# A change to a kernel

A Trainium2 kernel in Tile. Each change is traced through the code before it is run; then its result is given, and at the end why.

## The inputs

From the reference program:

~~~python
D_MODEL = 1024
BATCH = 1
SEQ = 512
DEPTH = 1
DEC_BATCH = 8
DEC_SEQ = 4
PAST_LEN = 2048
PAGE_SIZE = 128
MIX_W = D_MODEL
ATT_W = MIX_W // 2
HG_W = MIX_W - ATT_W
ATT_DH = 64
ATT_H = ATT_W // ATT_DH
DIL_PATTERNS = ((128, 1), (512, 4), (2048, 16))
MAX_WINDOW = 2048
Q_BLOCK = 128
HG_DK = 128
HG_H = HG_W // HG_DK
HG_DV = HG_W // HG_H
HG_CHUNK = 64
N_MEM = 256
X_H = 4
X_DH = 128
X_W = X_H * X_DH
D_FF = 2816
CONV_W = 3
EPS = 1e-6
IN_COLS = 3 * ATT_W + 4 * HG_W
IN_SPLITS = (ATT_W, 2 * ATT_W, 3 * ATT_W, 3 * ATT_W + HG_W, 3 * ATT_W + 2 * HG_W, 3 * ATT_W + 3 * HG_W)
kernel_name = 'hymba_hgrn2_dilated_decoder_step'
_drawn_inputs = setup_inputs
def setup_inputs(seed: int = 0) -> dict:
    key = jax.random.key(seed)
    ks = iter(jax.random.split(key, 40))
    nrm = lambda shape, scale=1.0: jax.random.normal(next(ks), shape, jnp.float32) * scale
    gain = lambda shape: 1.0 + 0.02 * jax.random.normal(next(ks), shape, jnp.float32)
    win_buf = min(MAX_WINDOW, PAST_LEN)
    return {
        'x_prompt': nrm((BATCH, SEQ, D_MODEL)),
        'x_sample': nrm((DEC_BATCH, DEC_SEQ, D_MODEL)),
        'cache_win_k': nrm((DEPTH, DEC_BATCH, win_buf, ATT_H, ATT_DH)),
        'cache_win_v': nrm((DEPTH, DEC_BATCH, win_buf, ATT_H, ATT_DH)),
        'state_hgrn': nrm((DEPTH, DEC_BATCH, HG_H, HG_DK, HG_DV), 0.1),
        'state_ffn_conv': nrm((DEPTH, DEC_BATCH, CONV_W - 1, D_FF)),
        'cache_mem_k': nrm((DEPTH, DEC_BATCH, N_MEM, X_H, X_DH)),
        'cache_mem_v': nrm((DEPTH, DEC_BATCH, N_MEM, X_H, X_DH)),
        'mem_prompt': nrm((BATCH, N_MEM, D_MODEL)),
        'hg_lb_logits': nrm((DEPTH + 1, HG_W)),
        'norm_mix': gain((DEPTH, D_MODEL)),
        'w_in': nrm((DEPTH, D_MODEL, IN_COLS), D_MODEL ** -0.5),
        'att_out_norm': gain((DEPTH, ATT_W)),
        'hg_out_norm': gain((DEPTH, HG_W)),
        'w_out': nrm((DEPTH, MIX_W, D_MODEL), MIX_W ** -0.5),
        'norm_cross': gain((DEPTH, D_MODEL)),
        'norm_mem': gain((DEPTH, D_MODEL)),
        'w_cq': nrm((DEPTH, D_MODEL, X_W), D_MODEL ** -0.5),
        'w_ck': nrm((DEPTH, D_MODEL, X_W), D_MODEL ** -0.5),
        'w_cv': nrm((DEPTH, D_MODEL, X_W), D_MODEL ** -0.5),
        'w_co': nrm((DEPTH, X_W, D_MODEL), X_W ** -0.5),
        'norm_ffn': gain((DEPTH, D_MODEL)),
        'w_gate': nrm((DEPTH, D_MODEL, D_FF), D_MODEL ** -0.5),
        'w_up': nrm((DEPTH, D_MODEL, D_FF), D_MODEL ** -0.5),
        'conv_w': nrm((DEPTH, CONV_W, D_FF), CONV_W ** -0.5),
        'conv_b': nrm((DEPTH, D_FF), 0.01),
        'w_down': nrm((DEPTH, D_FF, D_MODEL), D_FF ** -0.5),
        'norm_final': gain((D_MODEL,)),
    }
def setup_inputs(seed=0):
    import zlib
    import numpy as np
    out = dict(_drawn_inputs(seed))
    spreads = {}
    factors = {'att_out_norm': 4.812,
     'hg_out_norm': 8.0,
     'norm_cross': 8.0,
     'norm_mem': 2.866,
     'norm_ffn': 7.433,
     'conv_b': 34.638,
     'norm_final': 30.057}
    for name, (base, spread) in spreads.items():
        noise = np.random.default_rng([zlib.crc32(name.encode()), seed]).standard_normal(out[name].shape)
        drawn = base * np.exp(spread * noise) if base else spread * noise
        out[name] = __import__('jax').numpy.asarray(drawn.astype(out[name].dtype))
    for name, factor in factors.items():
        out[name] = (out[name] * factor).astype(out[name].dtype)
    return out
~~~

## The kernel

This version passes the check below. Parts that the changes do not touch are left out, as marked.

~~~python
import math
from contextlib import ExitStack
import numpy as np
import concourse.bass as bass
import concourse.tile as tile
from concourse import mybir
from concourse._compat import with_exitstack
F32 = mybir.dt.float32
F32R = mybir.dt.float32r
AF = mybir.ActivationFunctionType
ALU = mybir.AluOpType
AX = mybir.AxisListType
D = 1024
SEQ = 512
NB = 8
TS = 4
NS = NB * TS
N = SEQ + NS
KT = D // 128
# ... lines 20 to 35 left out
NR = len(ROWS)
HALF = NR // 2
QUART = NR // 4
AHEAD = 5
CUTS = ((0, 256), (256, 288))
CUT_A, CUT_B = slice(0, 256), slice(256, N)
PACE = (1, 1, 2)
# ... lines 43 to 48 stand in the diff
NCK = NR // 128
VEC_COLS = {}
CST_COLS = {}
def _span(table, name, n):
    at = sum(b - a for a, b in table.values())
    table[name] = (at, at + n)
for _n, _c in (("norm_mix", KT), ("norm_cross", KT), ("norm_mem", KT), ("norm_ffn", KT), ("norm_final", KT),
               ("att_out_norm", 4), ("hg_out_norm", 4), ("lb0", 4), ("lb1", 4), ("conv_w0", FT), ("conv_w1", FT),
               ("conv_w2", FT), ("conv_b", FT)):
    _span(VEC_COLS, _n, _c)
for _n, _c in (("ident", 128), ("ones", 128), ("blk64", 128), ("dist", 512), ("lnc", 512), ("dbias", NR + 2 * NS),
               ("mask_a", 96), ("mask_b", 96), ("mask_s", 96), ("batch", NB), ("h8", 8), ("h4", 4), ("sel8", 16),
               ("sel4", 16), ("sel32", 32), ("own", 2)):
    _span(CST_COLS, _n, _c)
NVEC = max(b for _, b in VEC_COLS.values())
NCST = max(b for _, b in CST_COLS.values())
# ... lines 65 to 71 left out
def _constants():
    c = np.zeros((128, NCST), np.float32)
    def put(name, a):
        lo, hi = CST_COLS[name]
# ... lines 76 to 80 left out
    dist = 384 + p[:, None] - np.arange(512)[None, :]
# ... lines 82 to 115 left out
class Sides:
    def __init__(self):
        self.live = []
    def add(self, gen):
        self.live.append(gen)
        return gen
    def pump(self):
        for g in list(self.live):
            if next(g, self) is self:
                self.live.remove(g)
    def drain(self, *gens):
        while any(g in self.live for g in gens):
# ... lines 128 to 134 stand in the diff
    act = ctx.enter_context(tc.tile_pool(name="act", bufs=1))
    wgt = ctx.enter_context(tc.tile_pool(name="wgt", bufs=1))
    strm_ctx = ExitStack()
    strm = strm_ctx.enter_context(tc.tile_pool(name="strm", bufs=1))
    psum = ctx.enter_context(tc.tile_pool(name="psum", bufs=1, space=bass.MemoryType.PSUM))
    ctx.enter_context(tc.manual_schedule())
    def A(name, shape=None, dt=F32):
        return act.tile(shape or [128, FW], dt, tag="a", name=name, bufs=NA)
    def R(name):
        return act.tile([128, FW], F32R, tag="a", name=name, bufs=NA)[:, :N]
    def small(name, n=1):
        return one.tile([128, n], F32, tag=f"small{n}", name=name, bufs=16)
    def PD(name):
        return psum.tile([128, 512], F32, tag="dense", name=name, bufs=2)
    def PX(name):
        return psum.tile([128, 512], F32, tag="aux", name=name, bufs=5)
    def PDEC(name):
# ... lines 152 to 164 stand in the diff
        sides.pump()
    def leave(dst, src, wait=4):
        def gen():
            for _ in range(wait):
                yield
            nc.sync.dma_start(dst, src)
        sides.add(gen())
    nc.scalar.preload_act_table_set(LN_SET)
    vec = one.tile([128, NVEC], F32, name="vec")
    cs = one.tile([128, NCST], F32, name="cs")
    eps = one.tile([128, 1], F32, name="eps")
    nc.gpsimd.memset(eps, EPS)
    def V(name, i=0):
        return vec[:, VEC_COLS[name][0] + i:VEC_COLS[name][0] + i + 1]
    def C(name):
# ... lines 180 to 189 stand in the diff
    for what, k0, k1 in FFN_ORDER:
        if what == "up":
            for j in range(k0, k1):
                specs += [w_up[j], w_gate[j]]
        else:
            if k1 == FT:
                resident.update(range(len(specs), len(specs) + KT))
            specs += [w_down[m][:, 128 * k0:128 * k1] for m in range(KT)]
    class Weights:
        def __init__(self):
            self.raw, self.hl, self.whole, self.i = {}, {}, {}, 0
        def load(self, i):
            if i < len(specs) and i not in self.raw and (i < 3 or i - 3 in self.hl):
                src = specs[i]
                if len(src.shape) == 2:
                    src = src.rearrange("p (k c) -> p k c", c=128)
                k = src.shape[1] * src.shape[2] // 128
                t = wgt.tile([128, 8, 128], F32, tag="wraw", name=f"wr{i}", bufs=3)
# ... lines 208 to 224 stand in the diff
                for hi, lo, k0, k1 in tiles:
                    n = k1 - k0
                    nc.scalar.copy(hi[:, :n, :], raw[:, k0:k1, :])
                    nc.vector.tensor_tensor(lo[:, :n, :], raw[:, k0:k1, :], hi[:, :n, :].bitcast(F32),
                                            op=ALU.subtract)
                    self.hl[i] += [(hi[:, j, :], lo[:, j, :]) for j in range(n)]
                self.whole[i] = tiles
        def take(self):
            self.load(self.i)
            self.split(self.i)
            return self.hl[self.i]
        def ahead(self):
            n = next(i for i in range(self.i, len(specs)) if i not in self.hl)
            for k in range(n + 1):
                self.load(k)
            self.split(n)
            for k in range(n, n + 4):
                self.load(k)
        def advance(self):
            for n in (1, 2, 3):
                self.load(self.i + n)
            self.split(self.i + 1)
            if self.i + 2 in resident:
                self.split(self.i + 2)
            self.i += 1
    ws = Weights()
    streams = []
    for g in range(2):
        for hf in range(2):
            for p in range(4):
                for qu in range(2):
                    k0 = HALF * hf + QUART * qu
# ... lines 257 to 266 left out
    for g in range(2):
        for c in range(2):
            for fh in range(2):
                streams.append((mv[4 * g:4 * g + 4, 128 * c:128 * c + 128, 256 * fh:256 * fh + 256]
                                .rearrange("b n d -> n b d"), 256))
    class Stream:
        def __init__(self):
            self.tiles, self.i, self.n = [], 0, 0
        def load(self):
            if self.n < len(streams):
                src, w = streams[self.n]
                t = strm.tile([128, 4, 256], F32, tag="st", name=f"st{self.n}", bufs=AHEAD)
                nc.sync.dma_start(t[:, :, :w], src)
                self.tiles.append(t)
                self.n += 1
        def take(self):
            self.load()
            t = self.tiles[self.i]
# ... lines 285 to 287 left out
    def passes(ps, w, xs, n0, n, order, between, first=True, last=True):
        for at, i in enumerate(order):
            (hi, lo), (xh, xl) = w[i], xs[i]
            for j, (a, b) in enumerate(((hi, xh), (hi, xl), (lo, xh))):
                nc.tensor.matmul(ps[:, :n], a, b[:, n0:n0 + n], start=(first and at == 0 and j == 0),
                                 stop=(last and at == len(order) - 1 and j == 2))
            if at == (len(order) + 1) // 2 - 1:
# ... lines 295 to 301 stand in the diff
                ws.advance()
            flush()
# ... lines 304 to 310 stand in the diff
        for c, cut in enumerate(cuts):
            half(w, xs, name, evac, cut, order, c == 0)
        if after is not None:
            pending.append(after)
    def dense_by_half(xs, count, name, evac, after=None, early=()):
        held = []
        for c, cut in enumerate(CUTS):
            for m in range(count):
                if c == 0:
                    held.append(ws.take())
                elif early and m in early:
                    ws.ahead()
                half(held[m], xs, f"{name}{m}", lambda ps, n0, n, m=m: evac(m, ps, n0, n), cut, None, c == 0)
                if after is not None:
                    pending.append(lambda m=m, c=c: after(m, c))
    def split_scaled(src, g, name):
        hi, lo = R(f"{name}h"), R(f"{name}l")
        nc.scalar.activation(hi, src, AF.Copy, scale=g)
        nc.vector.scalar_tensor_tensor(lo, src, g, hi.bitcast(F32), op0=ALU.mult, op1=ALU.subtract)
        return hi, lo
    def split_into(hl, src, g, c0, c1):
        hi, lo = (t[:, c0:c1] for t in hl)
        nc.scalar.activation(hi, src, AF.Copy, scale=g)
        nc.vector.scalar_tensor_tensor(lo, src, g, hi.bitcast(F32), op0=ALU.mult, op1=ALU.subtract)
    def split_plain(src, name):
        hi, lo = R(f"{name}h"), R(f"{name}l")
        nc.scalar.copy(hi, src)
        nc.vector.tensor_tensor(lo, src, hi.bitcast(F32), op=ALU.subtract)
        return hi, lo
    def rsqrt_rows(acc, c0, c1, mat, width, r, name):
        for n0, m in ((c0, c1 - c0),) if c1 - c0 <= 512 else CUTS:
            ps = PX(f"psr_{name}_{n0}")
            nc.tensor.matmul(ps[:, :m], mat, acc[:, n0:n0 + m], start=True, stop=True)
            yield
            nc.scalar.activation(r[:, n0:n0 + m], ps[:, :m], AF.Ln, bias=eps, scale=1.0 / width)
            nc.scalar.activation(r[:, n0:n0 + m], r[:, n0:n0 + m], AF.Exp, scale=-0.5)
    def at_once(gen):
        for _ in gen:
            pass
        yield from ()
    class SumSq:
        def __init__(self, name, adder=nc.vector):
            self.acc, self.name, self.adder, self.seen = A(f"acc_{name}"), name, adder, {}
        def add(self, src, n0=0):
            n = n0 + src.shape[1]
            i = self.seen[n0] = self.seen.get(n0, -1) + 1
            if i == 0:
                nc.scalar.activation(self.acc[:, n0:n], src, AF.Square)
            else:
# ... lines 360 to 439 stand in the diff
            proj_evac(out, scale, ps, n0, n)
        dense(xs, name, evac, after=(lambda: after(out)) if after else None)
        return out
    def by_token(src, name):
        ps = PX(f"pst_{name}")
        for c in range(4):
            nc.tensor.transpose(ps[:, 128 * c:128 * c + 128], src[:, 128 * c:128 * c + 128], C("ident"))
        return ps
    def by_token_s(src, out):
        nc.tensor.matmul(out, src[:, SEQ:N], C("ident"), start=True, stop=True)
    qbd = one.tile([128, NB, 4, 32], F32, tag="qbd", name="qbd_win", bufs=1)
    nc.gpsimd.memset(qbd, 0.0)
    knew = one.tile([128, 4, NS], F32, name="knew")
    vnew, vnew_in = one.tile([NS, 512], F32, name="vnew"), []
    dbias = C("dbias")
    def fill_qbd(p, q):
        for hh in range(2):
            rows = slice(64 * hh, 64 * hh + 64)
            at = 8 * p + 4 * hh
            nc.gpsimd.tensor_copy(qbd[rows, :, p, at:at + 4], q[rows, SEQ:N].rearrange("p (b t) -> p b t", t=TS))
    beats = [0]
    def pace():
        beats[0] += 1
        for _ in range(PACE[beats[0] % len(PACE)]):
# ... lines 464 to 543 left out
    def decode_finish(out):
# ... lines 545 to 562 left out
        sq, r = A("dsq"), A("dr")
# ... lines 564 to 573 left out
    def prompt_attention(p, q, k, v):
# ... lines 575 to 583 left out
        bias = [A(f"bias{p}{hh}") for hh in range(2)]
        for hh in range(2):
            nc.vector.scalar_tensor_tensor(bias[hh][:, :512], C("dist"), -(2.0 ** -(2 * p + hh + 1)), C("lnc"),
                                           op0=ALU.mult, op1=ALU.add)
# ... lines 588 to 618 left out
        def keep(qb):
            nk = 128 * qb + 128
            for hh in range(2):
# ... lines 622 to 624 left out
                else:
                    nc.scalar.copy(PT[qb, hh][:, :nk], T[qb, hh][:, :nk])
        def values(qb):
            for kt in range(qb + 1):
                sl = slice(128 * kt, 128 * kt + 128)
# ... lines 630 to 638 left out
            yield
        att, sq, r = A(f"att{p}"), A(f"asq{p}"), A(f"ar{p}")
        nc.scalar.copy(att[:, :SEQ], po)
        nc.scalar.activation(sq[:, :SEQ], po, AF.Square)
        yield
        yield
        yield from rsqrt_rows(sq, 0, SEQ, C("blk64"), 64, r, f"att{p}")
# ... lines 646 to 665 stand in the diff
        nc.scalar.activation(f[:, :N], f[:, :N], AF.Sigmoid)
# ... lines 667 to 672 stand in the diff
        nc.vector.scalar_tensor_tensor(q[:, :N], q[:, :N], 128.0 ** -0.5, sq_[:, :N], op0=ALU.mult, op1=ALU.mult)
        G = A(f"hG{h}")
        nc.gpsimd.memset(G[:, :N], 1.0)
        yield
        nc.vector.scalar_tensor_tensor(gt[:, :N], gt[:, :N], V("hg_out_norm", h), sg_[:, :N], op0=ALU.mult,
                                       op1=ALU.mult)
        bank_b = PX(f"psB{h}")
# ... lines 680 to 686 left out
        def diag_sample(lhs, rhs, slot):
            nc.tensor.matmul(bank_b[:NS, 384 + 32 * slot:416 + 32 * slot], lhs[:, SEQ:N], rhs[:, SEQ:N], start=True,
                             stop=True)
        def level_ops(w):
            n = N if w <= 2 else SEQ
            def half(t, i):
                return t[:, :n].rearrange("p (b s w) -> p b s w", s=2, w=w)[:, :, i, :]
            kq = A(f"kq{h}_{w}")
# ... lines 695 to 705 left out
        def level_products(w, kq):
# ... lines 707 to 709 left out
            elif w <= 16:
                if "a" not in bank:
                    bank["a"] = PX(f"psA{h}")
                diag_blocks(kq, kq, bank["a"], {4: 0, 8: 1, 16: 2}[w])
            elif w == 32:
                bank["l"] = PX(f"psL{h}")
                for c in range(4):
                    for j in (0, 64):
                        t0 = 128 * c + j
                        nc.tensor.matmul(bank["l"][j:j + 32, 128 * c + j + 32:128 * c + j + 64], kq[:, t0:t0 + 32],
                                         kq[:, t0 + 32:t0 + 64], start=True, stop=True)
            else:
                for c in range(4):
# ... lines 723 to 729 stand in the diff
        yield
        tmp, tmp2 = A(f"htm{h}"), A(f"htn{h}")
        v4 = lambda t: t[:, :384].rearrange("p (l c t) -> p l c t", l=3, c=4)
        m4 = lambda m: m.rearrange("p (l t) -> p l t", l=3)[:, :, None, :].to_broadcast([128, 3, 4, 32])
        sml = A(f"hsm{h}")
        ats = sml[:NS, 256:352]
        vs, ks = sml[:NS, 0:128], sml[:NS, 128:256]
        for i, w in enumerate(LEVELS):
            if w == 4:
                nc.vector.tensor_tensor(v4(tmp), v4(bank_b), m4(C("mask_b")), op=ALU.mult)
                nc.vector.tensor_tensor(ats, bank_b[:NS, 384:480], C("mask_s")[:NS, :], op=ALU.mult)
            if w == 32:
                nc.scalar.copy(vs, bank["a"][:NS, 384:512])
                nc.vector.tensor_tensor(v4(tmp2), v4(bank["a"]), m4(C("mask_a")), op=ALU.mult)
# ... lines 744 to 747 left out
            if w == 16:
                by_token_s(held["v"], bank["a"][:NS, 384:512])
            if i + 1 < len(LEVELS):
                kq = level_ops(LEVELS[i + 1])
            if w == 64:
                ftot, ftots = small(f"ftot{h}", 4), small(f"ftots{h}", 8)
                nc.vector.tensor_copy(ftot, f[:, 127:SEQ:128])
                nc.vector.tensor_copy(ftots, f[:, SEQ + 3:N:4])
# ... lines 756 to 819 left out
        nc.scalar.copy(o[:, :SEQ], po)
        pos = pin[:, 384:512]
        nc.tensor.matmul(pos[:, :NS], vs, ats[:, :32], start=True, stop=False)
        for i in range(2):
            nc.tensor.matmul(pos[:, :NS], inter[:, i, :], C("sel32"), start=False, stop=i == 1)
        yield
        nc.scalar.copy(o[:, SEQ:N], pos[:, :NS])
        for i in range(2):
            pu = PX(f"psu{h}{i}")
# ... lines 829 to 837 left out
    def hgrn_norm(h, o, gt):
        sq = A(f"hsq{h}")
        nc.scalar.activation(sq[:, :N], o[:, :N], AF.Square)
        nc.vector.tensor_tensor(o[:, :N], o[:, :N], gt[:, :N], op=ALU.mult)
        r = A(f"hr{h}")
        yield
        yield from rsqrt_rows(sq, 0, N, C("ones"), 128, r, f"hg{h}")
        nc.vector.tensor_tensor(o[:, :N], o[:, :N], r[:, :N], op=ALU.mult)
        mixed[4 + h] = split_plain(o[:, :N], f"om{h}")
    qT = []
    def project_q(p):
        qT.append(proj_in(f"q{p}", 64.0 ** -0.5, after=lambda q: fill_qbd(p, q)))
    mems, mem_acc = [], []
    def memory_in():
        acc = SumSq("mem")
        mem_acc.append(acc.acc)
        mraw = []
        for i in range(4):
# ... lines 856 to 858 left out
            mraw.append(m)
            yield
        for i in range(4):
            m, hi_lo = mraw[i], (R(f"mmh{i}"), R(f"mml{i}"))
            for a in range(2):
                cut = slice(256 * a, 256 * a + 256)
                split_into(hi_lo, m[:, cut], V("norm_mem", 2 * i + a), 256 * a, 256 * a + 256)
                mems.append(tuple(t[:, cut] for t in hi_lo))
                acc.add(m[:, cut])
                yield
    kT, prompts, hg = [], [], []
    def project_k(p):
        def after(k):
            leave(kT_out[128 * p:128 * p + 128, :], k[:, :N])
            nc.gpsimd.tensor_copy(knew[:, p, :], k[:, SEQ:N])
        kT.append(proj_in(f"k{p}", after=after))
    def project_v(p):
        def after(v):
            leave(vT_out[128 * p:128 * p + 128, :], v[:, :N])
            prompts.append(sides.add(prompt_attention(p, qT[p], kT[p], v)))
# ... lines 879 to 890 stand in the diff
        q = proj_in(f"hq{h}")
        proj_in(f"hg{h}", after=lambda gt: hg.append(sides.add(hgrn(h, f, q, gt, held))))
        proj_in(f"hv{h}", after=lambda v: held.update(v=v))
    decode = None
    for what, i in MIX_ORDER:
        if what == "h" and i == 3:
            mem_side = sides.add(memory_in())
        if what == "q":
            project_q(i)
            if i == 3:
                flush()
                decode = sides.add(decode_attention())
        elif what == "k":
            project_k(i)
        elif what == "v":
# ... lines 906 to 908 left out
    sides.drain(mem_side)
    r_mem = A("r_mem")
    r_tok = one.tile([128, 4], F32, name="r_tok")
    def mem_norm():
        ps = PX("psr_mem")
        nc.tensor.matmul(ps[:, :NMEM], C("ones"), mem_acc[0][:, :NMEM], start=True, stop=True)
# ... lines 915 to 917 left out
        for dst, src in ((r_mem[:, :NMEM], ps[:, :NMEM]), (r_tok, ps[:, NMEM:NMEM + 4])):
# ... lines 919 to 924 left out
    for h in range(XH):
        def evac(ps, n0, n, h=h):
            nc.vector.tensor_tensor(mk[h // 2][:, h % 2, :], ps[:, :NMEM], r_mem[:, :NMEM], op=ALU.mult)
            if h % 2:
                i = h // 2
                leave(mkT_out[256 * i:256 * i + 256, :].rearrange("(h p) n -> p h n", p=128), mk[i])
# ... lines 931 to 937 left out
    for c in range(4):
        ws.take()
        hi, lo = (t.rearrange("p k c -> p (k c)") for t in ws.whole[ws.i][0][:2])
        for i in range(2):
            xh, xl = mems[2 * c + i]
            cols = slice(512 * i, 512 * i + 512)
# ... lines 944 to 954 left out
    sides.drain(*prompts[:3], *hg)
    def add_to(m):
        def evac(ps, n0, n):
            nc.vector.tensor_tensor(x[m][:, n0:n0 + n], x[m][:, n0:n0 + n], ps[:, :n], op=ALU.add)
        return evac
    class NextNorm:
        def __init__(self, gain, name):
            self.gain, self.name, self.ssq, self.r = gain, name, SumSq(name, nc.gpsimd), A(f"r_{name}")
            self.hl = [None] * KT
        def take(self, m, c):
            n0, n = CUTS[c]
            if self.hl[m] is None:
                self.hl[m] = (R(f"{self.name}{m}h"), R(f"{self.name}{m}l"))
            split_into(self.hl[m], x[m][:, n0:n0 + n], V(self.gain, m), n0, n0 + n)
            self.ssq.add(x[m][:, n0:n0 + n], n0)
        def rows(self, c, wait):
            for _ in range(wait):
                yield
            n0, n = CUTS[c]
            for _ in rsqrt_rows(self.ssq.acc, n0, n0 + n, C("ones"), D, self.r, self.name):
                pass
    cross_in = NextNorm("norm_cross", "cx")
    def advance():
        release()
        ws.advance()
        sides.pump()
    def wo_evac(m, ps, n0, n):
        add_to(m)(ps, n0, n)
        cross_in.take(m, int(n0 > 0))
    held = []
    for m in range(WO_HALVES):
        held.append((ws.take(), PX(f"ps_wo{m}_0")))
        passes(held[m][1], held[m][0], mixed, 0, CUTS[0][1], WO_ORDER[:WO_EARLY], advance, True, False)
        sides.pump()
# ... lines 989 to 995 stand in the diff
    for m, (w, ps) in enumerate(held):
        half(w, mixed, f"wo{m}", lambda ps, n0, n, m=m: wo_evac(m, ps, n0, n), CUTS[1], WO_ORDER, False)
    for m in range(WO_HALVES, KT):
        dense(mixed, f"wo{m}", lambda ps, n0, n, m=m: wo_evac(m, ps, n0, n), order=WO_ORDER)
    flush()
    r_cross = cross_in.r
    sides.add(cross_in.rows(0, 1))
    sides.add(cross_in.rows(1, 3))
    cqbd = one.tile([128, NB, 4, 32], F32, tag="qbd", name="qbd_mem", bufs=1)
    nc.gpsimd.memset(cqbd, 0.0)
    co_hl = [(R(f"coh{h}"), R(f"col{h}")) for h in range(XH)]
    def split_psum(h, ps, c0, c1):
        hi, lo = (t[:, c0:c1] for t in co_hl[h])
        nc.scalar.copy(hi, ps)
        nc.vector.tensor_tensor(lo, ps, hi.bitcast(F32), op=ALU.subtract)
    def softmax_exp(ps, pt, name):
        mx, den = small(f"cmx{name}", 2), small(f"cden{name}", 2)
        nc.vector.tensor_reduce(mx, ps.rearrange("p (a n) -> p a n", a=2), axis=AX.X, op=ALU.max, negate=True)
        for a in range(2):
            sl = slice(256 * a, 256 * a + 256)
            nc.scalar.activation(pt[:, sl], ps[:, sl], AF.Exp, bias=mx[:, a:a + 1], accum_out=den[:, a:a + 1])
        return den
    def softmax_scale(pt, den):
        nc.vector.reciprocal(den, den)
        for a, eng in ((0, nc.vector), (1, nc.gpsimd)):
            sl = slice(256 * a, 256 * a + 256)
# ... lines 1022 to 1071 left out
        ps = PX(f"ps_cp{h}{part}")
# ... lines 1073 to 1116 left out
    sides.drain(*cross[0])
    ffn_in = NextNorm("norm_ffn", "ux")
    def co_after(m, c):
        ffn_in.take(m, c)
        if m == KT - 1:
            flush()
            sides.add(ffn_in.rows(c, 4 - c))
            if c == 0:
                sides.drain(*cross[1])
# ... lines 1126 to 1140 left out
    def ffn_up(j):
# ... lines 1142 to 1148 left out
        def evac(ps, n0, n):
            if n0 == 0:
                nc.vector.tensor_tensor(ug[:, 2:2 + n], ps[:, :n], r_ffn[:, :n], op=ALU.mult)
            else:
                nc.vector.tensor_tensor(ug[:, 2 + n0:2 + SEQ], ps[:, :SEQ - n0], r_ffn[:, n0:SEQ], op=ALU.mult)
                nc.vector.tensor_tensor(seg(ug)[:, :, 2:6], by_batch(ps[:, SEQ - n0:n]), by_batch(r_ffn[:, SEQ:N]),
                                        op=ALU.mult)
        def conv():
# ... lines 1157 to 1169 left out
            nc.gpsimd.tensor_tensor(by_batch(up[:, SEQ:N]), by_batch(up[:, SEQ:N]), seg(c)[:, :, 0:4], op=ALU.mult)
            for _ in range(5):
                yield
            hid[j] = split_plain(up[:, :N], f"h{j}")
        dense(ux, f"g{j}", evac, after=lambda: sides.add(conv()))
    def ffn_down(k0, k1):
        hs = [hid[j] for j in range(k0, k1)]
        if k1 < FT:
            for m in range(KT):
                dense(hs, f"d{k0}_{m}", add_to(m))
            return
        def after(m, c):
            n0, n = CUTS[c]
            cut = slice(n0, n0 + n)
            if m < KT - 1:
                ssq3.add(x[m][:, cut], n0)
            else:
                nc.scalar.activation(last_sq[:, cut], x[m][:, cut], AF.Square)
            if m in (1, 3, 6):
                nc.scalar.activation(y_at(m, c), x[m][:, cut], AF.Copy, scale=V("norm_final", m))
# ... lines 1190 to 1196 stand in the diff
            key, i = m // 2, m % 2
        else:
            key = next(g for g, (m0, m1) in enumerate(groups) if m0 <= m < m1)
# ... lines 1200 to 1205 stand in the diff
        n0, n = CUTS[c]
        cut = slice(n0, n0 + n)
        if c == 0:
            yield
        ps = PX(f"psr_final{c}")
        for i, sq in enumerate((ssq3.acc, last_sq)):
            nc.tensor.matmul(ps[:, :n], C("ones"), sq[:, cut], start=i == 0, stop=i == 1)
        nc.scalar.activation(r_fin[:, cut], ps[:, :n], AF.Ln, bias=eps, scale=1.0 / D)
        nc.scalar.activation(r_fin[:, cut], r_fin[:, cut], AF.Exp, scale=-0.5)
# ... lines 1215 to 1217 left out
        for key, (m0, m1) in enumerate([(i, i + 2) for i in range(0, KT, 2)] if c == 0 else groups):
            for m in range(m0, m1):
                out = y_at(m, c)
                if m in (1, 3, 6):
                    nc.gpsimd.tensor_tensor(out, out, r_fin[:, cut], op=ALU.mult)
                else:
                    nc.vector.scalar_tensor_tensor(out, x[m][:, cut], V("norm_final", m), r_fin[:, cut],
                                                   op0=ALU.mult, op1=ALU.mult)
            nc.sync.dma_start(yT[128 * m0:128 * m1, cut].rearrange("(m p) n -> p m n", p=128),
                              ys[key, c][:, :m1 - m0, :])
# ... lines 1228 to 1230 left out
        for _ in range(8):
# ... lines 1232 to 1235 left out
    for what, k0, k1 in FFN_ORDER:
# ... lines 1237 to 1245 left out
    sides.drain(*sides.live)
    sides.drain(sides.add(final(1)))
_OUTS = [("yT", (D, N)), ("kT_out", (512, N)), ("vT_out", (512, N)), ("st_out", (HGH, 128, 128)),
         ("conv_out", (128, FT, 18)), ("mkT_out", (512, NMEM)), ("mv_out", (NMEM, 512)), ("ss_out", (NB, HGH, 128, 128))]
def _layout(i):
    c = np.ascontiguousarray
    def cols(v):
        return np.reshape(v, (-1, 128)).T
    def strips(w):
        w = w[0]
        k, n = w.shape[0] // 128, w.shape[1] // 128
        return c(w.reshape(k, 128, n, 128).transpose(2, 1, 0, 3))
    x = np.concatenate([i["x_prompt"][0], i["x_sample"].reshape(NS, D)], 0)
    lb = i["hg_lb_logits"]
    cw = i["conv_w"][0]
    packed = [i["norm_mix"][0], i["norm_cross"][0], i["norm_mem"][0], i["norm_ffn"][0], i["norm_final"],
              i["att_out_norm"][0], i["hg_out_norm"][0], lb[0], lb[1], cw[0], cw[1], cw[2], i["conv_b"][0]]
    kw = i["cache_win_k"][0].reshape(NB, PAST, 512)
    vw = i["cache_win_v"][0].reshape(NB, PAST, 512)
    out = {
        "xT": c(x.T), "memT": c(i["mem_prompt"][0].T),
        "kwT": c(kw[:, ROWS].transpose(0, 2, 1)), "vw": c(vw[:, ROWS]),
        "s0": c(i["state_hgrn"][0]),
        "conv_in": c(i["state_ffn_conv"][0].reshape(NB, 2, FT, 128).transpose(3, 2, 0, 1).reshape(128, FT, 16)),
        "mkT": c(i["cache_mem_k"][0].transpose(0, 2, 3, 1)),
        "mv": c(i["cache_mem_v"][0].reshape(NB, NMEM, 512)),
# ... lines 1272 to 1277 stand in the diff
        if name == "w_ck":
            out["w_cv"] = c(i["w_cv"][0])
    return out
def kernel(**inputs):
    import concourse.bacc as _bacc
    import concourse.tile as _tile
    from concourse.bass_utils import run_bass_kernel_spmd as _run
    arrays = _layout({k: np.asarray(v) for k, v in inputs.items()})
    nc = _bacc.Bacc("TRN2", target_bir_lowering=False, num_devices=1)
    args = [nc.dram_tensor(f"in_{n}", a.shape, F32, kind="ExternalInput").ap() for n, a in arrays.items()]
# ... lines 1288 to 1291 left out
    o = {n: r[f"out_{n}"] for n, _ in _OUTS}
    yT, kT, vT = o["yT"], o["kT_out"], o["vT_out"]
    conv = o["conv_out"].transpose(1, 0, 2).reshape(DFF, 18)
    c = np.ascontiguousarray
    return (
        c(yT[:, :SEQ].T).reshape(1, SEQ, D),
        c(yT[:, SEQ:].T).reshape(NB, TS, D),
        c(kT[:, :SEQ].T).reshape(1, 1, SEQ, 8, 64),
        c(vT[:, :SEQ].T).reshape(1, 1, SEQ, 8, 64),
        o["st_out"].reshape(1, 1, HGH, 128, 128),
        c(conv[:, :2].T).reshape(1, 1, 2, DFF),
# ... lines 1303 to 1309 left out
~~~

## The check

Each version is built for the chip and then run in the instruction-level simulator with its race detector on. The run must end, and the outputs must be finite and agree with the reference within bounds. A version can fail by a data race, a semaphore race, a deadlock, NaN or inf, wrong values, a read of memory that it has not written, or a refusal by the build. The simulator fills memory that was never written with NaN and refuses most reads of bytes that still belong to an earlier tile. Tile gives a tile its slot at its first write; tiles of one tag take their slots in the order in which the code first writes them, while other ready work may be reordered; a deadlock over slots is found when the kernel is built.

## Change 1, to the kernel above

~~~diff
--- before.py
+++ after.py
@@ -43,6 +43,7 @@
 MIX_ORDER = (("h", 0), ("q", 0), ("q", 1), ("q", 2), ("q", 3), ("k", 0), ("k", 1), ("k", 2), ("k", 3), ("h", 1),
              ("v", 0), ("h", 2), ("v", 1), ("h", 3), ("v", 2), ("v", 3))
 WO_ORDER = (4, 5, 6, 0, 1, 7, 2, 3)
+HG_WAIT = (2, 0)
 CO_EARLY = (2, 3)
 WO_HALVES = 3
 WO_EARLY = 7
@@ -128,7 +129,7 @@
             self.pump()
 @with_exitstack
 def tile_decoder_step(ctx: ExitStack, tc: tile.TileContext, xT, memT, kwT, vw, s0, conv_in, mkT, mv, vecs, cst,
-                      w_in, w_out, w_cq, w_ck, w_cv, w_co, w_gate, w_up, w_down,
+                      w_first, w_in, w_out, w_cq, w_ck, w_cv, w_co, w_gate, w_up, w_down,
                       yT, kT_out, vT_out, st_out, conv_out, mkT_out, mv_out, ss_out):
     nc = tc.nc
     one = ctx.enter_context(tc.tile_pool(name="one", bufs=1))
@@ -152,13 +153,12 @@
         return psum.tile([128, 512], F32, tag="dec", name=name, bufs=1)
     sides = Sides()
     evacs, pending = [], []
-    holding = [N]
     def release():
-        while evacs and evacs[0][0] < holding[0]:
-            evacs.pop(0)[1]()
+        while evacs:
+            evacs.pop(0)()
     def flush():
         release()
-        while pending and not evacs:
+        while pending:
             pending.pop(0)()
     def step():
         flush()
@@ -180,10 +180,13 @@
         return cs[:, CST_COLS[name][0]:CST_COLS[name][1]]
     specs = []
     for what, i in MIX_ORDER:
+        if (what, i) == ("h", 0):
+            specs.append(w_in[20])
+            continue
         specs += [w_in[c + i] for c in {"q": (0,), "k": (4,), "v": (8,), "h": (16, 12, 24, 20)}[what]]
     specs += [w_ck[i] for i in range(4)]
     specs += [w_cv[256 * i:256 * i + 256, :].rearrange("(k p) c -> p k c", p=128) for i in range(4)]
-    resident = {0, 1, 2, *range(len(specs), len(specs) + WO_HALVES)}
+    resident = {*range(len(specs), len(specs) + WO_HALVES)}
     specs += [w_out[i] for i in range(8)]
     resident |= {*range(len(specs), len(specs) + 12)}
     specs += [w_cq[i] for i in range(4)] + [w_co[i] for i in range(8)]
@@ -208,17 +211,15 @@
                 dst = t[:, :k, :]
                 if src.shape[2] != 128:
                     dst = dst.rearrange("p k c -> p (k c)").rearrange("p (k c) -> p k c", c=src.shape[2])
-                for k0, k1 in ((0, 2), (2, k)) if i == 0 else ((0, src.shape[1]),):
-                    nc.sync.dma_start(dst[:, k0:k1], src[:, k0:k1])
+                nc.sync.dma_start(dst, src)
                 self.raw[i] = (t, k)
         def split(self, i):
             if i < len(specs) and i not in self.hl:
                 raw, k = self.raw[i]
                 self.hl[i] = []
                 if i in resident:
-                    cuts = (0, 2, 4, 8) if i == 0 else range(0, k + 1, 4)
-                    tiles = [(A(f"wh{i}_{c}", [128, 4, 128], F32R), A(f"wl{i}_{c}", [128, 4, 128], F32R), c, e)
-                             for c, e in zip(cuts, cuts[1:])]
+                    tiles = [(A(f"wh{i}_{c}", [128, 4, 128], F32R), A(f"wl{i}_{c}", [128, 4, 128], F32R), c, c + 4)
+                             for c in range(0, k, 4)]
                 else:
                     tiles = [(wgt.tile([128, 8, 128], F32R, tag="whi", name=f"wh{i}", bufs=2),
                               wgt.tile([128, 8, 128], F32R, tag="wlo", name=f"wl{i}", bufs=2), 0, k)]
@@ -295,7 +296,7 @@
                 between()
     def half(w, xs, name, evac, cut, order=None, advance=True):
         n0, n = cut
-        ps = (PX if holding[0] < N and len(evacs) < 4 else PD)(f"ps_{name}_{n0}")
+        ps = PD(f"ps_{name}_{n0}")
         def between():
             release()
             if advance:
@@ -304,7 +305,7 @@
             if len(xs) > 4:
                 sides.pump()
         passes(ps, w, xs, n0, n, order or range(len(xs)), between)
-        evacs.append((n0, lambda: evac(ps, n0, n)))
+        evacs.append(lambda: evac(ps, n0, n))
         sides.pump()
     def dense(xs, name, evac, cuts=CUTS, after=None, order=None):
         w = ws.take()
@@ -360,80 +361,84 @@
                 sq = A(f"sq_{self.name}_{n0}_{i}")
                 nc.scalar.activation(sq[:, n0:n], src, AF.Square)
                 self.adder.tensor_tensor(self.acc[:, n0:n], self.acc[:, n0:n], sq[:, n0:n], op=ALU.add)
-    nc.sync.dma_start(vec, vecs)
+    mid = CST_COLS["dist"][0]
     xin = [A(f"x_{i}") for i in range(KT)]
     xs = [(R(f"xm{i}h"), R(f"xm{i}l")) for i in range(KT)]
-    mid = CST_COLS["dist"][0]
-    def x_load(i, c):
-        n0, n = CUTS[c]
-        nc.sync.dma_start(xin[i][:, n0:n0 + n], xT[128 * i:128 * i + 128, n0:n0 + n])
-    def x_split(i, c):
-        n0, n = CUTS[c]
-        split_into(xs[i], xin[i][:, n0:n0 + n], V("norm_mix", i), n0, n0 + n)
-    x_load(0, 0)
-    ws.load(0)
-    for i in range(1, KT):
-        x_load(i, 0)
-    ws.load(1)
-    nc.sync.dma_start(cs[:, :mid], cst[:, :mid])
-    ws.load(2)
+    wf = [A(f"wf{i}", [128, 384]) for i in range(KT)]
+    r_mix, mix_acc = A("r_mix"), A("acc_mix")
+    def x_load(i, c0, c1):
+        nc.sync.dma_start(xin[i][:, c0:c1], xT[128 * i:128 * i + 128, c0:c1])
+    nc.sync.dma_start(vec, vecs)
     for i in range(KT):
-        x_load(i, 1)
-    for i in range(KT):
-        x_split(i, 0)
         if i == 0:
-            ws.split(0)
-    ws.load(3)
+            x_load(i, 0, 256)
+        else:
+            x_load(i, 0, N)
+        nc.sync.dma_start(wf[i], w_first[i])
+        if i == 0:
+            x_load(i, 256, N)
+        elif i == 2:
+            nc.sync.dma_start(cs[:, :mid], cst[:, :mid])
+        elif i >= 5:
+            ws.load(i - 5)
     nc.sync.dma_start(cs[:, mid:], cst[:, mid:])
     for _ in range(AHEAD - 1):
         stream.load()
-    r_mix, mix_acc = A("r_mix"), [A("acc_mix0"), A("acc_mix1")]
-    def mix_squares(c):
-        cut = slice(CUTS[c][0], sum(CUTS[c]))
-        for i in range(KT):
-            pool = i in (1, 3, 5)
-            acc = mix_acc[int(pool)][:, cut]
-            sq = A(f"sq_mix{c}_{i}")[:, cut] if i > 1 else acc
-            if pool:
-                nc.gpsimd.tensor_tensor(sq, xin[i][:, cut], xin[i][:, cut], op=ALU.mult)
-            else:
-                nc.scalar.activation(sq, xin[i][:, cut], AF.Square)
-            if i > 1:
-                (nc.gpsimd if pool else nc.vector).tensor_tensor(acc, acc, sq, op=ALU.add)
-        nc.vector.tensor_tensor(mix_acc[0][:, cut], mix_acc[0][:, cut], mix_acc[1][:, cut], op=ALU.add)
-    def mix_rows(c):
-        for _ in rsqrt_rows(mix_acc[0], CUTS[c][0], sum(CUTS[c]), C("ones"), D, r_mix, f"mix{c}"):
-            pass
-    def mix_norm():
-        holding[0] = 0
-        yield
-        yield
-        yield
-        for i in range(KT):
-            x_split(i, 1)
-        mix_squares(0)
-        yield
-        yield
-        mix_squares(1)
-        sides.add(lower_bound())
-        yield
-        yield
-        yield
-        mix_rows(0)
-        holding[0] = CUTS[1][0]
-        yield
-        yield
-        yield
-        mix_rows(1)
-        holding[0] = N
-    sides.add(mix_norm())
-    sides.pump()
+    wf_hl = []
+    for i in range(KT):
+        hi, lo = A(f"wfh{i}", [128, 384], F32R), A(f"wfl{i}", [128, 384], F32R)
+        for c0, c1 in ((0, 256), (256, N)) if i == 0 else ((0, N),):
+            split_into(xs[i], xin[i][:, c0:c1], V("norm_mix", i), c0, c1)
+            if c0 == 0:
+                nc.scalar.copy(hi, wf[i])
+                nc.vector.tensor_tensor(lo, wf[i], hi.bitcast(F32), op=ALU.subtract)
+        wf_hl.append((hi, lo))
+        sq = A(f"sq_mix{i}") if i else mix_acc
+        nc.scalar.activation(sq[:, :N], xin[i][:, :N], AF.Square)
+        if i:
+            (nc.gpsimd if i < KT - 1 else nc.vector).tensor_tensor(mix_acc[:, :N], mix_acc[:, :N], sq[:, :N],
+                                                                   op=ALU.add)
+    ws.split(0)
+    lbt = one.tile([128, 4, 4], F32, name="lbt")
+    l0 = vec[:, VEC_COLS["lb0"][0]:VEC_COLS["lb0"][1]]
+    l1 = vec[:, VEC_COLS["lb1"][0]:VEC_COLS["lb1"][1]]
+    mxl, e0, e1, lb1m = (lbt[:, i, :] for i in range(4))
+    nc.vector.tensor_tensor(mxl, l0, l1, op=ALU.max)
+    nc.vector.tensor_tensor(e0, l0, mxl, op=ALU.subtract)
+    nc.vector.tensor_tensor(e1, l1, mxl, op=ALU.subtract)
+    nc.scalar.activation(lbt[:, 1:3, :], lbt[:, 1:3, :], AF.Exp)
+    nc.vector.tensor_tensor(e1, e0, e1, op=ALU.add)
+    nc.vector.reciprocal(e1, e1)
+    nc.vector.tensor_tensor(e0, e0, e1, op=ALU.mult)
+    nc.vector.tensor_scalar(lb1m, e0, -1.0, 1.0, op0=ALU.mult, op1=ALU.add)
+    first = [A(f"h{n}0") for n in "fqg"]
+    banks = [[(PX if (t, c) != (2, 1) else PDEC)(f"ps_first{t}_{c}") for c in range(2)] for t in range(3)]
+    def first_products(k):
+        hi, lo = wf_hl[k]
+        xh, xl = xs[k]
+        for c, t in ((c, t) for c in range(2) for t in range(3)):
+            n0, n = CUTS[c]
+            cols = slice(128 * t, 128 * t + 128)
+            for j, (a, b) in enumerate(((hi, xh), (hi, xl), (lo, xh))):
+                nc.tensor.matmul(banks[t][c][:, :n], a[:, cols], b[:, n0:n0 + n], start=k == 0 and j == 0,
+                                 stop=k == KT - 1 and j == 2)
+    for k in range(KT - 1):
+        first_products(k)
+    for n0, n in CUTS:
+        ps = PD(f"psr_mix_{n0}")
+        nc.tensor.matmul(ps[:, :n], C("ones"), mix_acc[:, n0:n0 + n], start=True, stop=True)
+        nc.scalar.activation(r_mix[:, n0:n0 + n], ps[:, :n], AF.Ln, bias=eps, scale=1.0 / D)
+        nc.scalar.activation(r_mix[:, n0:n0 + n], r_mix[:, n0:n0 + n], AF.Exp, scale=-0.5)
+    first_products(KT - 1)
     def proj_evac(out, scale, ps, n0, n):
         if scale is None:
             nc.vector.tensor_tensor(out[:, n0:n0 + n], ps[:, :n], r_mix[:, n0:n0 + n], op=ALU.mult)
         else:
             nc.vector.scalar_tensor_tensor(out[:, n0:n0 + n], ps[:, :n], scale, r_mix[:, n0:n0 + n],
                                            op0=ALU.mult, op1=ALU.mult)
+    for t in range(3):
+        for c, (n0, n) in enumerate(CUTS):
+            proj_evac(first[t], None, banks[t][c], n0, n)
     def proj_in(name, scale=None, after=None):
         out = A(name)
         def evac(ps, n0, n):
@@ -646,20 +651,6 @@
         nc.vector.tensor_tensor(att[:, :SEQ], att[:, :SEQ], r[:, :SEQ], op=ALU.mult)
         att_parts(p)
         split_into(mixed[p], att[:, :SEQ], V("att_out_norm", p), 0, SEQ)
-    lbt = one.tile([128, 4, 4], F32, name="lbt")
-    l0 = vec[:, VEC_COLS["lb0"][0]:VEC_COLS["lb0"][1]]
-    l1 = vec[:, VEC_COLS["lb1"][0]:VEC_COLS["lb1"][1]]
-    mxl, e0, e1, lb1m = (lbt[:, i, :] for i in range(4))
-    def lower_bound():
-        nc.vector.tensor_tensor(mxl, l0, l1, op=ALU.max)
-        nc.vector.tensor_tensor(e0, l0, mxl, op=ALU.subtract)
-        nc.vector.tensor_tensor(e1, l1, mxl, op=ALU.subtract)
-        nc.scalar.activation(lbt[:, 1:3, :], lbt[:, 1:3, :], AF.Exp)
-        yield
-        nc.vector.tensor_tensor(e1, e0, e1, op=ALU.add)
-        nc.vector.reciprocal(e1, e1)
-        nc.vector.tensor_tensor(e0, e0, e1, op=ALU.mult)
-        nc.vector.tensor_scalar(lb1m, e0, -1.0, 1.0, op0=ALU.mult, op1=ALU.add)
     mixed = [None] * 8
     def hgrn(h, f, q, gt, held):
         sq_, sg_ = A(f"hqs{h}"), A(f"hgs{h}")
@@ -667,6 +658,7 @@
         nc.scalar.activation(sq_[:, :N], q[:, :N], AF.Sigmoid)
         nc.scalar.activation(sg_[:, :N], gt[:, :N], AF.Sigmoid)
         nc.scalar.preload_act_table_set(LN_SET)
+        yield
         nc.vector.tensor_scalar(f[:, :N], f[:, :N], lb1m[:, h:h + 1], e0[:, h:h + 1], op0=ALU.mult, op1=ALU.add)
         k = A(f"hk{h}")
         nc.vector.tensor_scalar(k[:, :N], f[:, :N], -1.0, 1.0, op0=ALU.mult, op1=ALU.add)
@@ -723,7 +715,8 @@
                     t0 = 128 * c
                     nc.tensor.matmul(bank["l"][0:64, t0 + 64:t0 + 128], kq[:, t0:t0 + 64], kq[:, t0 + 64:t0 + 128],
                                      start=True, stop=True)
-        yield
+        for _ in range(HG_WAIT[h > 0]):
+            yield
         diag_blocks(k, q, bank_b, 0)
         diag_sample(k, q, 0)
         kq = level_ops(1)
@@ -879,12 +872,8 @@
         proj_in(f"v{p}", after=after)
     def project_hgrn(h):
         held = {}
-        if not ws.i:
-            z = [A(f"h{n}{h}") for n in "fqg"]
-            def after(m, c):
-                if (m, c) == (2, 1):
-                    hg.append(sides.add(hgrn(h, *z, held)))
-            dense_by_half(xs, 3, f"hz{h}", lambda m, ps, n0, n: proj_evac(z[m], None, ps, n0, n), after)
+        if h == 0:
+            hg.append(sides.add(hgrn(h, *first, held)))
             proj_in(f"hv{h}", after=lambda v: held.update(v=v))
             return
         f = proj_in(f"hf{h}")
@@ -989,7 +978,7 @@
     sides.drain(*prompts, *hg)
     for m, (w, ps) in enumerate(held):
         passes(ps, w, mixed, 0, CUTS[0][1], WO_ORDER[WO_EARLY:], sides.pump, False, True)
-        evacs.append((0, lambda m=m, ps=ps: wo_evac(m, ps, 0, CUTS[0][1])))
+        evacs.append(lambda m=m, ps=ps: wo_evac(m, ps, 0, CUTS[0][1]))
         sides.pump()
         flush()
     sides.drain(decode)
@@ -1190,7 +1179,7 @@
             if m == KT - 1 and c == 0:
                 sides.add(final(0))
         dense_by_half(hs, KT, "dz", lambda m, ps, n0, n: add_to(m)(ps, n0, n), after)
-    ys, last_sq, groups = {}, A("sq_last"), ((0, 2), (2, 5), (5, 8))
+    ys, last_sq, groups = {}, A("sq_last"), ((0, 1), (1, 3), (3, 5), (5, 8))
     def y_at(m, c):
         n = CUTS[c][1]
         if c == 0:
@@ -1200,6 +1189,7 @@
             i = m - groups[key][0]
         if (key, c) not in ys:
             ys[key, c] = (A(f"y{key}_{c}")[:, :2 * n].rearrange("p (m n) -> p m n", m=2) if c == 0 else
+                          A(f"y{key}_{c}")[:, None, :n] if key == 0 else
                           wgt.tile([128, 3, n], F32, tag="wraw", name=f"y{key}_{c}", bufs=3))
         return ys[key, c][:, i, :]
     def final(c):
@@ -1272,6 +1262,7 @@
         "vecs": c(np.concatenate([cols(v) for v in packed], 1)),
         "cst": _constants(),
     }
+    out["w_first"] = c(strips(i["w_in"])[[16, 12, 24]].transpose(2, 1, 0, 3)).reshape(KT, 128, 384)
     for name in ("w_in", "w_out", "w_cq", "w_ck", "w_co", "w_gate", "w_up", "w_down"):
         w = strips(i[name])
         out[name] = w if name != "w_down" else w.reshape(w.shape[0], 128, -1)
~~~

### Trace

**Step 1. The hunks in order.**
- `HG_WAIT = (2, 0)` is new. The signature gains `w_first` between `cst` and `w_in`.
- `holding` goes; `evacs` holds plain callables; `release` and `flush` empty their lists.
- `specs` keeps only `w_in[20]` for head 0; `resident` loses 0, 1, 2.
- `load` issues one DMA; `split` cuts resident tiles at `c, c + 4`.
- `half` uses PD only.
- The start is rewritten: `wf`, `wfh`, `wfl`, one `mix_acc`, `lbt` moved up, six product banks (five "aux", one "dec"), `psr_mix` in "dense", `first` results.
- `hgrn` gains a yield, and one yield becomes `HG_WAIT[h > 0]` yields. `project_hgrn(0)` uses `first`.
- The wo `evacs.append` changes form. `groups` has four entries, with key 0 of c=1 in tag "a".
- `_layout` adds `w_first`.

**Step 2. Host layout and argument order.** `strips` gives [strip, p, k, c]. Picking [16, 12, 24] gives [3, 128, 8, 128]; `transpose(2, 1, 0, 3)` gives [8, 128, 3, 128], reshaped to 8 x 128 x 384. So `w_first[k][p, 128*t + c]` is row 128k+p of strip t. Strips 16, 12, 24 are f, q, g, and `first` is built over "fqg", the order of `hgrn(h, f, q, gt, held)`. The key is inserted after `"cst"` and before the `w_in` loop, matching the signature. The call itself is in lines left out.

**Step 3. Does the weight cursor still line up?** spec 0 is now `w_in[20]`, and the first `ws.take()` is in `proj_in("hv0")`. Next come q0 to q3 with `w_in[0..3]`. The later resident ranges use `len(specs)`, so they shift along. At start, i=5, 6, 7 load specs 0, 1, 2 into the three "wraw" slots; `ws.split(0)` then reads raw 0. In hv0, `advance` loads 1, 2, 3; the guard `i - 3 in self.hl` holds for 3 because 0 is split. `split(1)` takes the second "whi" slot. `split(2)` is issued inside q0's first half, after both halves of hv0 are written, so its slot's readers are already issued. No cycle arises.

**Step 4. Can `c + 4` run beyond k?** Resident strips have k=8 (w_out, w_cq), k=4 (w_co) or the last w_down range, whose bounds are left out. The old `zip(cuts, cuts[1:])` dropped any remainder, leaving too few `hl` pairs for `w[i]` in `passes`, an index error in a version that passes. Thus k is a multiple of 4, and both forms give the same tiles.

**Step 5. New SBUF operands.** `xin[0]` is written in columns 0:256 and 256:N, and split in the same two cuts. Other rows arrive whole. `wf[i]` is DMA-written 384 columns wide before `nc.scalar.copy(hi, wf[i])`; `lo` follows from `hi`. The matmul takes `a[:, cols]`, 128 x 128 F32R, and `b` of 256 or 288 columns. The tiles are 384 wide, under the 512 columns that resident tiles already use in tag "a". `.bitcast` is called on a whole tile; `ws.whole` tiles already take `.rearrange` directly, so an AP-like tile is plausible, though no printed line does a bitcast on one.

**Step 6. Slots of tag "a".** Loads hold 8 xin + 16 xs + 8 wf = 32. `mix_acc` makes 33. Each trip adds `wfh`, `wfl` and a square, and frees wf, xin and the square, so the peak is about 36. `r_mix` and the three `first` tiles leave 16+16+2+3 = 37 if nothing is freed. The old start held 8+16 plus 14 resident halves (6+4+4), two accumulators, `r_mix`, a square and results: more than 40. NA is not printed, but demand fell here.

**Step 7. PSUM.** `banks` gives t=0 both, t=1 both and t=2 c=0 to aux: five tiles for five slots; (2,1) takes the single dec bank. First writes at k=0 go c=0 t=0,1,2, then c=1 t=0,1,2. Each has its own 2 KiB bank, at most 288 x 4 = 1152 bytes. Start is at k=0 j=0, stop at k=7 j=2. The skill's PSUM page warns that two open groups sharing a bank and quadrant cannot both clear bits; here no two open groups share one, and `psr_mix` sits in the two dense banks. All six are read by `proj_evac` before any later aux or dec tile is written. Each VectorE evacuation has one PSUM input, which is legal.

**Step 8. Statistics.** `mix_acc` is written by the Square at i=0, added on GpSimd for i=1..6 and on VectorE for i=7, all in SBUF. `C("ones")` lies below `mid`, and `cs[:, :mid]` is loaded at i=2. `eps` is set earlier. `r_mix` is written for both cuts before `proj_evac`. The lower-bound block reads `vec` and writes `e0` and `lb1m` before `hgrn` exists. The removed `lower_bound` generator left no other printed user.

**Step 9. Is `held["v"]` ready?** Each half pumps twice, once in `between` and once at its end. hv0 therefore gives pumps 1 to 4. Its last evacuation and `held.update` run in q0's first `between`, before pump 5. For h=0, next 1 ends after the sigmoids, 2 after memset of G, 3 and 4 at the two waits, and 5 reaches `diag_blocks` and `level_ops(1)`. The printed use `by_token_s(held["v"], ...)` comes at w == 16, later still. For h>0, `diag_blocks` stays in the third segment, one yield moved earlier. Lines 744 to 747 are left out, but they too run after next 5.

**Step 10. Evacuation queue.** Both printed appends now push callables and `release` calls `evacs.pop(0)()`. `pending` runs only after evacuations, as before. The old tuple form survives nowhere in print.

**Step 11. Output groups.** For c=1, m=0 gives key 0 in tag "a", shape [128, 1, 288], first written in `final(1)`. m=1, 3, 6 first write keys 1, 2, 3: exactly three "wraw" tiles, at most 3 x 288 = 864 of 1024 columns. All w_down strips are split during c=0, so those slots are free. Indices are m1→0, m2→1, m3→0, m4→1, m5..7→0..2. The DMA uses `[:, :m1 - m0, :]`, one block for key 0, with matching destination. The c=0 path tests c first and is unchanged.

**Step 12. Delay of head 0.** Two extra yields keep head 0's aux banks two pumps longer beside `decode_attention`. Part of its aux use is in left-out lines; a slot cycle there is possible but nothing printed shows one.

**Step 13. Weighing.** No fault was found. The riskiest new access is the six-bank product with `PDEC` for (2, 1), closed by the `proj_evac` loop that empties every bank before `hgrn` or decode starts. Residual doubt lies in the aux timing and the unseen lines. The forecast is a pass.

Verdict before the run: it passes the check (chance of passing: 85 in 100).

### Result

The version passed the check.

## Why change 1 passed

A near version read memory that it had not written, or went out of bounds:

~~~text
RuntimeError: Attempt to read data for sbuf tensor lbt_399 (id: 88) accessed memory that's uninitialized
~~~

From that version to this one (the hunks that bear on the fault; 3 others are left out):

~~~diff
--- before.py
+++ after.py
@@ -399,4 +400,16 @@
                                                                    op=ALU.add)
     ws.split(0)
+    lbt = one.tile([128, 4, 4], F32, name="lbt")
+    l0 = vec[:, VEC_COLS["lb0"][0]:VEC_COLS["lb0"][1]]
+    l1 = vec[:, VEC_COLS["lb1"][0]:VEC_COLS["lb1"][1]]
+    mxl, e0, e1, lb1m = (lbt[:, i, :] for i in range(4))
+    nc.vector.tensor_tensor(mxl, l0, l1, op=ALU.max)
+    nc.vector.tensor_tensor(e0, l0, mxl, op=ALU.subtract)
+    nc.vector.tensor_tensor(e1, l1, mxl, op=ALU.subtract)
+    nc.scalar.activation(lbt[:, 1:3, :], lbt[:, 1:3, :], AF.Exp)
+    nc.vector.tensor_tensor(e1, e0, e1, op=ALU.add)
+    nc.vector.reciprocal(e1, e1)
+    nc.vector.tensor_tensor(e0, e0, e1, op=ALU.mult)
+    nc.vector.tensor_scalar(lb1m, e0, -1.0, 1.0, op0=ALU.mult, op1=ALU.add)
     first = [A(f"h{n}0") for n in "fqg"]
     banks = [[(PX if (t, c) != (2, 1) else PDEC)(f"ps_first{t}_{c}") for c in range(2)] for t in range(3)]
@@ -639,18 +652,4 @@
         att_parts(p)
         split_into(mixed[p], att[:, :SEQ], V("att_out_norm", p), 0, SEQ)
-    lbt = one.tile([128, 4, 4], F32, name="lbt")
-    l0 = vec[:, VEC_COLS["lb0"][0]:VEC_COLS["lb0"][1]]
-    l1 = vec[:, VEC_COLS["lb1"][0]:VEC_COLS["lb1"][1]]
-    mxl, e0, e1, lb1m = (lbt[:, i, :] for i in range(4))
-    def lower_bound():
-        nc.vector.tensor_tensor(mxl, l0, l1, op=ALU.max)
-        nc.vector.tensor_tensor(e0, l0, mxl, op=ALU.subtract)
-        nc.vector.tensor_tensor(e1, l1, mxl, op=ALU.subtract)
-        nc.scalar.activation(lbt[:, 1:3, :], lbt[:, 1:3, :], AF.Exp)
-        yield
-        nc.vector.tensor_tensor(e1, e0, e1, op=ALU.add)
-        nc.vector.reciprocal(e1, e1)
-        nc.vector.tensor_tensor(e0, e0, e1, op=ALU.mult)
-        nc.vector.tensor_scalar(lb1m, e0, -1.0, 1.0, op0=ALU.mult, op1=ALU.add)
     mixed = [None] * 8
     def hgrn(h, f, q, gt, held):
@@ -660,4 +659,5 @@
         nc.scalar.activation(sg_[:, :N], gt[:, :N], AF.Sigmoid)
         nc.scalar.preload_act_table_set(LN_SET)
+        yield
         nc.vector.tensor_scalar(f[:, :N], f[:, :N], lb1m[:, h:h + 1], e0[:, h:h + 1], op0=ALU.mult, op1=ALU.add)
         k = A(f"hk{h}")
@@ -837,5 +838,4 @@
         nc.vector.tensor_tensor(o[:, :N], o[:, :N], r[:, :N], op=ALU.mult)
         mixed[4 + h] = split_plain(o[:, :N], f"om{h}")
-    sides.add(lower_bound())
     qT = []
     def project_q(p):
~~~

The easiest place to break is the first read of `lb1m` in `hgrn`. Head 0 now enters `sides` before any dense pass has pumped it, through `hg.append(sides.add(hgrn(h, *first, held)))`.

In the near version `lower_bound` was itself a side, added by `sides.add(lower_bound())` just before. Each `pump` runs one segment of each side. Its first segment stopped at the `yield` after the Exp, so `lb1m` was unwritten and `e0` not yet normalised. In the same pump `hgrn`, with no `yield` after its table preload, reached `nc.vector.tensor_scalar(f[:, :N], f[:, :N], lb1m[:, h:h + 1], e0[:, h:h + 1], ...)`. The message names an uninitialised read of `lbt`, which fits: the first segment writes `mxl`, `e0` and `e1`, so `lb1m` is the part of `lbt` still unwritten at that read.

Here the whole block, ending in `nc.vector.tensor_scalar(lb1m, e0, -1.0, 1.0, ...)`, is straight code before `first`, so its writes are traced before any reader. The `yield` added in `hgrn` would by itself also put the read after the second segment (not run).

The kernel before the change was protected because `mix_norm` added `lower_bound` while the halves of `dense_by_half` were still being pumped, and head 0's `hgrn` joined only after the last of them. The deciding rule, that the part of a tile which a VectorE instruction reads must be written before the read, comes from the check and its message; the order comes from the code.

On a chip. No chip run of this version is shown, and a pass in the simulator leaves that open.

The trace in hindsight. The forecast was right. Step 8 decided it: the block writes `e0` and `lb1m` "before `hgrn` exists".

Step 12 is false: "Two extra yields keep head 0's aux banks two pumps longer". Both extra yields stand before `diag_blocks(k, q, bank_b, 0)`, the first printed write of `bank_b`, and a tile takes its slot at its first write. That call moves from the third segment to the fifth, so use starts two pumps later and is not lengthened by them.

Step 6 is false where it says that the loads hold 32 tiles. The DMAs write only `xin` and `wf`, 16 tiles, and each `xs` pair takes its slots at its split in the loop; the peak of about 36, reached in the last trip, stands. For the old start it also counts `r_mix` and results beside `xin`, although `mix_rows(0)` first writes `r_mix` after `mix_squares(1)` has read `xin` for the last time and the evacuations were held until then. Without them the count is 8 + 16 + 14 + 2 + 1 = 41, so the conclusion that demand fell stands.

Step 13 ranked the product banks riskiest, whereas the near version failed at `lbt`. Step 5 guessed at `.bitcast` on a whole tile; steps 2, 4, 6, 9 and 12 touched left-out lines. The pass settles for the build and simulator the doubts about bitcast, argument order, slots and aux timing.

To carry over. When a generator that interleaved work is added earlier, or the dense passes that used to run before it are removed, count pump by pump which segment writes each small shared tile and which segment first reads it.
